# A change to a kernel

A Trainium2 kernel in Tile. Each change is traced through the code before it is run; then its result is given, and at the end why.

## The inputs

From the reference program:

~~~python
D_MODEL = 2048
BATCH = 1
SEQ = 512
DEPTH = 1
MIX_WIDTH = D_MODEL
ATTN_HEADS = 8
HEAD_DIM = 128
ATTN_WIDTH = ATTN_HEADS * HEAD_DIM
LRU_HEADS = 8
LRU_WIDTH = MIX_WIDTH - ATTN_WIDTH
LRU_BLOCK = LRU_WIDTH // LRU_HEADS
CONV_WIDTH = 4
LRU_C = 8.0
D_FF = 4 * D_MODEL
Q_BLOCK = 128
N_MOD = 6
IN_COLS = 3 * ATTN_WIDTH + 2 * LRU_WIDTH
EPS = 1e-6
kernel_name = "hymba_stickbreak_rglru_sqrelu_adaln"
_drawn_inputs = setup_inputs
def setup_inputs(seed: int = 0) -> dict:
    key = jax.random.key(seed)
    ks = jax.random.split(key, 24)
    f32 = jnp.float32
    nrm = lambda k, shape, s: jax.random.normal(k, shape, f32) * s
    u = jax.random.uniform(ks[11], (DEPTH, LRU_WIDTH), f32, 0.9, 0.999)
    a_base = u ** (1.0 / LRU_C)
    lru_lambda = jnp.log(a_base) - jnp.log1p(-a_base)
    return {
        "x": nrm(ks[0], (BATCH, SEQ, D_MODEL), 1.0),
        "c": nrm(ks[1], (BATCH, D_MODEL), 1.0),
        "w_ada": nrm(ks[2], (DEPTH, D_MODEL, N_MOD * D_MODEL), 0.5 * D_MODEL ** -0.5),
        "b_ada": nrm(ks[3], (DEPTH, N_MOD * D_MODEL), 0.02),
        "g_norm_mix": 1.0 + nrm(ks[4], (DEPTH, D_MODEL), 0.02),
        "w_in": nrm(ks[5], (DEPTH, D_MODEL, IN_COLS), D_MODEL ** -0.5),
        "w_conv": nrm(ks[6], (DEPTH, CONV_WIDTH, LRU_WIDTH), CONV_WIDTH ** -0.5),
        "b_conv": nrm(ks[7], (DEPTH, LRU_WIDTH), 0.02),
        "w_rg_a": nrm(ks[8], (DEPTH, LRU_HEADS, LRU_BLOCK, LRU_BLOCK), LRU_BLOCK ** -0.5),
        "b_rg_a": nrm(ks[9], (DEPTH, LRU_WIDTH), 0.02),
        "w_rg_x": nrm(ks[10], (DEPTH, LRU_HEADS, LRU_BLOCK, LRU_BLOCK), LRU_BLOCK ** -0.5),
        "b_rg_x": nrm(ks[12], (DEPTH, LRU_WIDTH), 0.02),
        "lru_lambda": lru_lambda,
        "g_attn_out": 1.0 + nrm(ks[13], (DEPTH, ATTN_WIDTH), 0.02),
        "g_lru_out": 1.0 + nrm(ks[14], (DEPTH, LRU_WIDTH), 0.02),
        "w_out": nrm(ks[15], (DEPTH, MIX_WIDTH, D_MODEL), MIX_WIDTH ** -0.5),
        "g_norm_mlp": 1.0 + nrm(ks[16], (DEPTH, D_MODEL), 0.02),
        "w_mlp_in": nrm(ks[17], (DEPTH, D_MODEL, D_FF), D_MODEL ** -0.5),
        "w_mlp_out": nrm(ks[18], (DEPTH, D_FF, D_MODEL), D_FF ** -0.5),
        "g_norm_final": 1.0 + nrm(ks[19], (D_MODEL,), 0.02),
    }
def setup_inputs(seed=0):
    import zlib
    import numpy as np
    out = dict(_drawn_inputs(seed))
    spreads = {}
    factors = {'g_norm_mix': 8.0,
     'b_conv': 4.353,
     'b_rg_a': 37.388,
     'b_rg_x': 30.725,
     'g_attn_out': 105.027,
     'g_lru_out': 111.875,
     'g_norm_mlp': 17.925,
     'g_norm_final': 24.5}
    for name, (base, spread) in spreads.items():
        noise = np.random.default_rng([zlib.crc32(name.encode()), seed]).standard_normal(out[name].shape)
        drawn = base * np.exp(spread * noise) if base else spread * noise
        out[name] = __import__('jax').numpy.asarray(drawn.astype(out[name].dtype))
    for name, factor in factors.items():
        out[name] = (out[name] * factor).astype(out[name].dtype)
    return out
~~~

## The kernel

This version passes the check below. Parts that the changes do not touch are left out, as marked.

~~~python
import itertools
import math
from contextlib import ExitStack
import concourse.bass as bass
import concourse.tile as tile
from concourse import bass_isa
from concourse import mybir
from concourse._compat import with_exitstack
F32 = mybir.dt.float32
F32R = mybir.dt.float32r
AF = mybir.ActivationFunctionType
ALU = mybir.AluOpType
PSUM = bass.MemoryType.PSUM
P = 128
S = 512
D = 2048
NK = D // P
HEADS = 8
AW = 1024
DFF = 8192
EPS = 1e-6
QSCALE = 128.0 ** -0.5
C_BADA = 0
C_GMIX = 96
C_GMLP = 112
C_GFIN = 128
C_GATT = 144
C_GLRU = 152
C_CONV = 160
C_BCONV = 192
C_BRA = 200
C_BRX = 208
C_LAM = 216
NPK = 224
SH1, SC1, GT1, SH2, SC2, GT2 = range(6)
URGENT = 150
EVAC = 88
PAD, SHIFT = 8, 16
BUFS = {"cb": 2, "a": 64, "ga": 2, "n": 5}
COLS = {
# ... lines 41 to 43 left out
STAGES = {
# ... lines 45 to 49 left out
BANKS = ["mm"] * 4 + ["z"] * 3 + ["o"]
BANKS2 = ["o"] + ["z"] * 3 + ["mm"] * 4
PBUFS = {"mm": 4, "z": 3, "o": 1}
# ... lines 53 to 66 left out
):
    nc = tc.nc
    sp = ctx.enter_context(tc.tile_pool(name="sp", bufs=1))
    region = {}
    pools, split_tag = {}, itertools.cycle(["w4"] * 4 + ["w5"])
    def stage(name):
        side, tags = STAGES[name]
        for tag in [t for t, (_, _, s) in pools.items() if s == side]:
            del pools[tag]
        region[side].close()
        pool = region[side].enter_context(tc.tile_pool(name=name, bufs=1, reuse_waits="tile", side=side))
        for tag, bufs in tags.items():
            pools[tag] = pool, bufs, side
            new(tag)
    pp = ctx.enter_context(tc.tile_pool(name="pp", bufs=1, space=PSUM))
    dp = ctx.enter_context(tc.tile_pool(name="dp", bufs=1, space=bass.MemoryType.DRAM))
    count = [0]
    def T(tag, dt=F32, cols=None):
        return new(next(split_tag) if tag == "w4" else tag, dt, cols)
    def new(tag, dt=F32, cols=None):
        count[0] += 1
        pool, bufs = (sp, BUFS[tag]) if tag in BUFS else pools[tag][:2]
        return pool.tile([P, cols or COLS[tag]], dt, tag=tag, name=f"{tag}_{count[0]}", bufs=bufs)
    def bank(tag):
        count[0] += 1
        return pp.tile([P, S], F32, tag=tag, name=f"ps_{tag}_{count[0]}", bufs=PBUFS[tag])
    def const(cols, name, dt=F32):
        return sp.tile([P, cols], dt, tag=name, name=name)
    act = nc.scalar.activation
    stt = nc.vector.scalar_tensor_tensor
    tt = nc.vector.tensor_tensor
    mm = nc.tensor.matmul
    def f32(ap):
        return ap.bitcast(F32)
    def low(out, full, high):
        tt(out=out, in0=full, in1=f32(high), op=ALU.subtract)
    def split(full, tag):
        h = T(tag, F32R)
        act(h, full, AF.Copy)
        lo = T(tag, F32R)
        low(lo, full, h)
        return h, lo
    vec = const(NPK, "vec")
    ones, ntri, nones_r = const(P, "ones"), const(P, "ntri", F32R), const(P, "nones_r", F32R)
    top = ctx.enter_context(tc.tile_pool(name="top", bufs=1, side="right"))
    cmask, eps, gm2 = const(P, "cmask"), const(1, "eps"), const(NK, "gm2")
    nspl, spe, shb = const(HEADS, "nspl"), const(HEADS, "spe"), const(2 * HEADS, "shb")
    mods, gm1, spl = (top.tile([P, n], F32, tag=t, name=t) for n, t in ((96, "mods"), (NK, "gm1"), (HEADS, "spl")))
# ... lines 115 to 123 left out
    def col(base, j):
        return vec[:, base + j : base + j + 1]
# ... lines 126 to 149 left out
    def later(ins):
        return tc.keep_in_program_order(ins)
    def mod(m, j):
        return mods[:, m * NK + j : m * NK + j + 1]
    class Rows:
        def __init__(self, *ms):
            self.todo = [(m * NK + j, q) for m in ms for j in range(NK) for q in range(2)]
            self.tiles = {}
        def load(self, n, tags):
            queue = nc.sync if tags is MID else nc.sync if tags is LATE else nc.sync
            for _ in range(n):
                if self.todo and tags:
                    i, q = self.todo.pop(0)
                    t = T(next(tags))[:, :1024]
                    later(queue.dma_start(t, w_adaT[i * P : (i + 1) * P, q * 1024 : (q + 1) * 1024]))
                    self.tiles[i, q] = t
# ... lines 166 to 186 left out
    MID = itertools.cycle(["x"])
    LATE = itertools.cycle(["x", "tt"])
    tags2 = [MID]
    def weights(src, tag=None, urgent=URGENT, pin=False):
        n = src.shape[-1] if len(src.shape) == 2 else src.shape[1] * src.shape[2]
        with tc.high_priority(offset=urgent):
# ... lines 193 to 205 left out
    class Half:
        def __init__(self, ap, tok):
            self.ap, self.tok = ap, tok
        def __getitem__(self, at):
            assert at[1] == self.tok
            return self.ap
    def mm3(out, wh, wl, ah, al, start, stop, pin=False, **kw):
        first = mm(out, wh, ah, start=start, stop=False, **kw)
        if pin:
            later(first)
        mm(out, wh, al, start=False, stop=False, **kw)
        mm(out, wl, ah, start=False, stop=stop, **kw)
    def blk(o):
        return slice(o * P, (o + 1) * P)
    class Lane:
        def __init__(self):
            self.queue, self.wait = [], 0.0
        def add(self, *gens):
            self.queue += gens
        def next(self):
            if not self.queue:
                return False
            try:
                self.wait += next(self.queue[0]) or 0.0
            except StopIteration:
                self.queue.pop(0)
            return True
        def run(self, dt):
            self.wait -= dt
            while self.wait <= 1e-6 and self.next():
                pass
            if not self.queue:
                self.wait = max(self.wait, 0.0)
        def drain(self):
            while self.next():
                pass
            self.wait = 0.0
    bg, bgl, bg2 = Lane(), Lane(), Lane()
    def tick(dt=1.0):
        for lane in (bg, bgl, bg2):
            lane.run(dt)
    def ending(load, step, ks, done, dt=0.5):
        w = [load(k) for k in ks]
        for o in range(4):
            for k, w_ in zip(ks, w):
                step(k, w_, [o])
            done(o)
            tick(dt)
    def group(banks, ks, src, operand, done, begun=(0, None)):
        def step(k, w, os=range(4)):
            for o in os:
                mm3(banks[o], w[0][:, blk(o)], w[1][:, blk(o)], *operand(k), k == ks[0], k == ks[-1])
        for i, k in enumerate(ks[:-2]):
            if i == begun[0] and begun[1]:
                begun[1]()
            step(k, weights(src(k)))
            tick()
        ending(lambda k: weights(src(k)), step, ks[-2:], done)
    def rnorm(*args):
        return list(rnorm_steps(*args))[1]
    def rnorm_steps(accs, n, ptag, tok=slice(0, S), r=None):
        m = T("n")[:, tok]
        if ptag is None:
# ... lines 269 to 284 left out
        tt(out=m, in0=m, in1=r, op=ALU.mult)
        stt(out=m, in0=m, scalar=-0.5, in1=r, op0=ALU.mult, op1=ALU.mult)
        stt(out=r, in0=m, scalar=1.5, in1=r, op0=ALU.add, op1=ALU.mult)
        yield r_
    def add_square(acc, src, tmp, first):
        if first:
            act(acc, src, AF.Square)
        else:
            act(tmp, src, AF.Square)
            tt(out=acc, in0=acc, in1=tmp, op=ALU.add)
    XR, XG = 3 * AW, 4 * AW
    acc = T("n")
    xs, xhl, hT = {}, {}, {}
    def load_x(k):
        xs[k] = T("a")
        with tc.high_priority(offset=XPRI):
            ins = nc.sync.dma_start(xs[k], xT[blk(k), :])
            if k == 0:
                later(ins)
        add_square(acc, xs[k], T("n"), k == 0)
    def prep1(k, tags):
        rows.row(SC1, k, tags)
        g = gm1[:, k : k + 1]
        stt(out=g, in0=mod(SC1, k), scalar=1.0, in1=col(C_GMIX, k), op0=ALU.add, op1=ALU.mult)
        h, lo = T("a", F32R), T("a", F32R)
        act(h, xs[k], AF.Copy, scale=g)
        stt(out=lo, in0=xs[k], scalar=g, in1=f32(h), op0=ALU.mult, op1=ALU.subtract)
        xhl[k] = h, lo
    def prep2(k):
        rows.row(SH1, k, EARLY)
        t = xs[k]
        stt(out=t, in0=t, scalar=gm1[:, k : k + 1], in1=r1, op0=ALU.mult, op1=ALU.mult)
        h, lo = T("a", F32R), T("a", F32R)
        act(h, t, AF.Identity, bias=mod(SH1, k))
        stt(out=lo, in0=t, scalar=mod(SH1, k), in1=f32(h), op0=ALU.add, op1=ALU.subtract)
        hT[k] = (h, lo)
    def copy(i, out, src):
        if i % 2:
            act(out, src, AF.Copy)
        else:
            nc.vector.tensor_copy(out, src)
    AHEAD, XPRI = 3, 42
    def weights1(k, halves=(0, 1)):
        return [weights(w_in[blk(k), XR + i * 512 : XR + (i + 1) * 512], tag="a", urgent=min(k * 28, URGENT), pin=True) for i in halves]
    RPRI = 250
    EARLY = itertools.cycle(["x", "tt"] * 3 + ["x"])
# ... lines 331 to 370 left out
    def src_v(k, h0, n):
        return w_in[blk(k), 2 * AW + h0 * P : 2 * AW + (h0 + n) * P]
    def qk_evac(bs, h0, os=range(4)):
        for b in os:
            h, lo = T("a", F32R), T("a", F32R)
            s = QSCALE if b < 2 else 1.0
            with tc.high_priority(offset=EVAC):
                act(h, bs[b], AF.Copy, scale=s)
                stt(out=lo, in0=bs[b], scalar=s, in1=f32(h), op0=ALU.mult, op1=ALU.subtract)
            qk[(b // 2, h0 + b % 2)] = (h, lo)
    def v_mm(bs, w, k, os=range(4)):
        (ah, al), (wh, wl) = hT[k], w
        for b in os:
            mm(bs[b], ah[:, blk(b)], wh, start=k == 0, stop=False)
            mm(bs[b], al[:, blk(b)], wh, start=False, stop=False)
            mm(bs[b], ah[:, blk(b)], wl, start=False, stop=k == NK - 1)
    v_tiles = {}
    def v_evac(bs, h0, os=range(4)):
# ... lines 389 to 411 left out
    def qk_group(h0, begun=(0, None)):
        bs = [bank("mm") for _ in range(4)]
        group(bs, range(NK), lambda k: src_qk[blk(k), :, h0 * P : (h0 + 2) * P], lambda k: hT[k], lambda o: qk_evac(bs, h0, [o]), begun)
    def v_group(h0):
        bs = [bank("mm") for _ in range(4)]
        load, step = lambda k: weights(src_v(k, h0, 4)), lambda k, w, os: v_mm(bs, w, k, os)
        for k in range(NK - 2):
            step(k, load(k), range(4))
            tick()
        ending(load, step, range(NK - 2, NK), lambda o: v_evac(bs, h0, [o]))
# ... lines 422 to 431 left out
        tt(out=spl, in0=spl, in1=e, op=ALU.add)
# ... lines 433 to 453 left out
        tt(out=t, in0=t, in1=r1, op=ALU.mult)
# ... lines 455 to 478 left out
        tt(out=y, in0=pi, in1=y, op=ALU.mult)
        yield 0.5
    def scans(os):
# ... lines 482 to 486 left out
        for i, o in enumerate(os):
# ... lines 488 to 491 left out
            yield 0.5
        for i, o in enumerate(os):
            act(m[i], m[i], AF.Sqrt)
        for i, o in enumerate(os):
            y = conv_y[o]
            tt(out=y, in0=m[i], in1=y, op=ALU.mult)
# ... lines 498 to 500 left out
    def lru_out(o0):
        for o in range(o0, o0 + 4):
            act(xg_t[o], xg_t[o], AF.Gelu_apprx_tanh)
        yield 1.0
        for o in range(o0, o0 + 4):
            g = xg_t[o]
            tt(out=g, in0=conv_y[o], in1=g, op=ALU.mult)
            add_square(acc_l, g, T("n"), o == 0)
            yield 1.0
    acc_a = T("n")
    AT = {0: (0, 0), 1: (1, 0), 3: (1, 384), 2: (2, 0)}
    TB = [(0, 512), (512, 512), (1024, 256)]
    def cols(j, t0):
        b, off = AT[j]
        return slice(off + t0 - P * j, off + S - P * j)
    def tcols(j, t0):
        b, off = AT[j]
        return slice(TB[b][0] + off + t0 - P * j, TB[b][0] + off + S - P * j)
    def scores(hd):
        (qh, ql), (kh, kl) = qk[(0, hd)], qk[(1, hd)]
        zb = [bank("z") for _ in range(3)]
        for j in (0, 1, 3, 2):
            out = zb[AT[j][0]][:, cols(j, P * j)]
            mm3(
                out, kh[:, blk(j)], kl[:, blk(j)], qh[:, P * j :], ql[:, P * j :], j != 3, False, pin=j == 0,
                skip_group_check=True,
            )
        e = T("tt")
        for b, v in ((0, slice(0, P)), (1, slice(0, P)), (1, slice(384, S)), (2, slice(0, P))):
            tt(out=zb[b][:, v], in0=zb[b][:, v], in1=cmask, op=ALU.add)
        for b, (o, n) in enumerate(TB):
            act(e[:, o : o + n], zb[b][:, :n], AF.Abs)
        act(e, e, AF.Exp, scale=-1.0)
        act(e, e, AF.Ln, bias=1.0)
        for b, (o, n) in enumerate(TB):
            stt(out=e[:, o : o + n], in0=zb[b][:, :n], scalar=0.0, in1=e[:, o : o + n], op0=ALU.max, op1=ALU.add)
        nh, nl = T("tt", F32R), T("tt", F32R)
        with tc.high_priority(offset=EVAC):
            act(nh, e, AF.Copy)
            low(nl, e, nh)
        return zb, nh, nl
    def shares(zb, nh, nl):
        pin = True
        for part in (nh, nl):
            for j, i in ((j, i) for j in (0, 1, 3, 2) for i in range(j, 4)):
                st = ntri if i == j else nones_r
                ins = mm(
                    zb[AT[j][0]][:, cols(j, P * i)], st, part[:, tcols(i, P * i)], start=False,
                    stop=i == 3 and part is nl, skip_group_check=True,
                )
                if pin:
                    later(ins)
                pin = False
        w = T("tt")
        for b, (o, n) in enumerate(TB):
            act(w[:, o : o + n], zb[b][:, :n], AF.Exp)
        wh, wl = T("tt", F32R), T("tt", F32R)
        act(wh, w, AF.Copy)
        low(wl, w, wh)
        return w, wh, wl
    def values(hd, w, wh, wl):
        ob = bank("o")
        for j in range(4):
            vh, vl = vt[(hd, j)]
            c = tcols(j, P * j)
            mm3(ob[:, P * j :], vh, vl, wh[:, c], wl[:, c], j == 0, j == 3, pin=j == 0)
        o = T("a")
        act(o, ob, AF.Copy)
        add_square(acc_a, o, w[:, :S], hd == 0)
        o_t.append(o)
# ... lines 571 to 585 left out
    def adas(m):
        for j in range(NK):
            if tags2[0] is MID:
                rows2.row(m, j, MID)
                yield pace[0]
            else:
                for q in range(2):
                    rows2.row(m, j, LATE, q)
                    yield pace[0] / 2
        ready.add(m)
    pace = [3.2]
    def ensure(m):
        while m not in ready:
            assert bg2.next()
    mixed = {}
    def mix(k, src, gcol, r):
        stt(out=src, in0=src, scalar=gcol, in1=r, op0=ALU.mult, op1=ALU.mult)
        mixed[k] = split(src, "a")
    def attn_mix():
        r_a = rnorm([acc_a], AW, None)
        yield 2.0
        for o in range(HEADS):
            mix(o, o_t[o], col(C_GATT, o), r_a)
            yield 1.6
    def lru_mix():
        r_l = rnorm([acc_l], AW, None)
        yield 0.93
        for o in range(HEADS):
            mix(HEADS + o, xg_t[o], col(C_GLRU, o), r_l)
            yield 0.42
    def xg_group(o0, tags):
        bs = [bank(t) for t in tags]
        def evac(b):
            t = T("a")
            copy(b, t, bs[b])
            xg_t[o0 + b] = t
        group(bs, range(NK), lambda k: w_in[blk(k), XG + o0 * P : XG + (o0 + 4) * P], lambda k: hT[k], evac)
    bgl.add(lru_shift(), *[conv(o) for o in range(4)])
    bg.add(pair(0))
    qk_group(2)
    bg.drain()
    bg.add(pair(2))
    bg2.add(adas(GT1), adas(SC2), adas(SH2))
    v_group(4)
    bg.drain()
    pace[0] = 1.6
    def recurrence():
        pace[0] = 3.2
        bgl.add(*[gates(o) for o in range(4)], scans(range(4)), *[conv(o) for o in range(4, 8)])
    qk_group(4, (8, recurrence))
    bg.add(pair(4))
    qk_group(6, (8, lambda: bgl.add(*[gates(o) for o in range(4, 8)], scans(range(4, 8)))))
    bg.drain()
    bg.add(pair(6))
    xg_group(0, BANKS[:4])
    bg.drain()
    bgl.drain()
    bg.add(attn_mix())
    bgl.add(lru_out(0))
    tags2[0] = LATE
    rows2.load(5, LATE)
    xg_group(4, BANKS[4:])
    bg.drain()
    bgl.add(lru_out(4))
    bgl.add(lru_mix())
    x1 = {}
    acc1 = T("n")
    ALL = slice(0, S)
    def product(bs, src, operand, ks, tok, first=None, last=None, held=None, keep=None, each=None, part=None, urgent=URGENT):
        first = ks[0] if first is None else first
        last = ks[-1] if last is None else last
        w = {}
        def chunk(bs, k, os=range(4)):
            (wh, wl), (ah, al) = w[k], operand(k)
            for o in os:
                mm3(
                    bs[o][:, tok], wh[:, blk(o)], wl[:, blk(o)], ah[:, tok], al[:, tok], k == first, k == last,
                    skip_group_check=True,
                )
        for k in ks:
            if held is not None and k in held:
                wh, wl = held[k]
            else:
                wh, wl = weights(src(k), keep and keep.get(k), urgent)
                if keep and k in keep:
                    held[k] = (wh, wl)
            w[k] = wh, wl
            if each is None:
                chunk(bs, k)
                tick()
        if each is not None:
            for o in range(len(bs)):
                for i, k in enumerate(ks):
                    part(o, i)
                    chunk(bs, k, [o])
                    tick(0.25)
                each(o)
    def out_src(g):
        return lambda k: w_out[blk(k), g * 512 : (g + 1) * 512]
    def out_evac(outs, g, tok, held=None):
        for o in range(4):
            k = g * 4 + o
            if k not in x1:
                x1[k] = T("a")
            if held:
                xr_ = held[o // 2][:, o % 2 * S : (o % 2 + 1) * S]
            else:
                xr_ = T("n")
                nc.sync.dma_start(xr_[:, tok], xT[blk(k), tok])
            t = x1[k][:, tok]
            stt(out=t, in0=outs[o], scalar=mod(GT1, k), in1=xr_[:, tok], op0=ALU.mult, op1=ALU.add)
            add_square(acc1[:, tok], t, xr_[:, tok], k == 0)
    A_, L_ = list(range(HEADS)), list(range(HEADS, NK))
    mx = lambda k: mixed[k]
    b0, b1 = [bank(t) for t in BANKS[:4]], [bank(t) for t in BANKS[4:]]
    pace[0] = 2.2
    product(b0, out_src(0), mx, A_, ALL, 0, NK - 1)
    product(b1, out_src(1), mx, A_, ALL, 0, NK - 1)
    bgl.drain()
    pace[0] = 2.2
    product(b0, out_src(0), mx, L_, ALL, 0, NK - 1)
    ensure(GT1)
    out_evac(b0, 0, ALL)
    product(b1, out_src(1), mx, L_, ALL, 0, NK - 1)
    out_evac(b1, 1, ALL)
    b0 = [bank(t) for t in BANKS[:4]]
    product(b0, out_src(2), mx, A_, ALL, last=NK - 1)
    ensure(SC2)
    ensure(SH2)
    stage("sums")
    product(b0, out_src(2), mx, L_, ALL, first=0)
    out_evac(b0, 2, ALL)
    stage("mlp")
    stt(
        out=gm2, in0=mods[:, SC2 * NK : (SC2 + 1) * NK], scalar=1.0, in1=vec[:, C_GMLP : C_GMLP + NK],
        op0=ALU.add, op1=ALU.mult,
    )
    KP = NK // 2
    NG = DFF // 512
    HT = 256
    A, B = slice(0, HT), slice(HT, S)
    q_ = lambda i: slice(i * HT, (i + 1) * HT)
    raw_h, raw_l, fin, fin2, half2, other, sums_ = {}, {}, {}, {}, {}, {}, {}
    partD = [dp.tile([P, 6 * S], F32, name=f"part_{g}") for g in range(NG)]
    sumD = [dp.tile([P, 4 * S], F32, name=f"sum_{g}") for g in range(NG)]
    LAST = NG - 4, NG - 3
    p21D = [dp.tile([P, 2 * S], F32, name=f"p21_{g}") if g in LAST else None for g in range(NG)]
    x1D = [dp.tile([P, S], F32, name=f"x1_{k}") for k in range(NK)]
    x2D = [dp.tile([P, S], F32, name=f"x2_{k}") for k in range(4)]
    def prep_a(r2):
        for k in PAIRED:
            j, c = k % KP, k // KP
            if c == 0:
                fin[j], raw_h[j], raw_l[j] = T("a"), T("a", F32R), T("a", F32R)
            t = T("n")[:, :HT]
            stt(out=t, in0=x1[k][:, A], scalar=gm2[:, k : k + 1], in1=r2[:, A], op0=ALU.mult, op1=ALU.mult)
            h = raw_h[j][:, q_(c)]
            act(h, t, AF.Identity, bias=mod(SH2, k))
            act(fin[j][:, q_(c)], t, AF.Identity, bias=mod(SH2, k))
            stt(out=raw_l[j][:, q_(c)], in0=t, scalar=mod(SH2, k), in1=f32(h), op0=ALU.add, op1=ALU.subtract)
            yield 0.7
    def prep_b(r2):
        for k in BACK:
            j, c = k % KP, k // KP
            if c == 0:
                fin2[j] = T("a")
            t = T("n")[:, :HT]
            stt(out=t, in0=x1[k][:, B], scalar=gm2[:, k : k + 1], in1=r2[:, B], op0=ALU.mult, op1=ALU.mult)
            hl = T("a", F32R)
            act(hl[:, q_(0)], t, AF.Identity, bias=mod(SH2, k))
            act(fin2[j][:, q_(c)], t, AF.Identity, bias=mod(SH2, k))
            stt(out=hl[:, q_(1)], in0=t, scalar=mod(SH2, k), in1=f32(hl[:, q_(0)]), op0=ALU.add, op1=ALU.subtract)
            (half2 if c else other)[j] = hl
            yield 0.8
    def sums():
        for j in range(KP)[::-1]:
            f1, f2 = fin[j], fin2[j]
            s12, s34 = T("n"), T("n")
            tt(out=s12[:, q_(0)], in0=f2[:, q_(0)], in1=f2[:, q_(1)], op=ALU.subtract)
            tt(out=s34[:, q_(0)], in0=f1[:, q_(0)], in1=f2[:, q_(0)], op=ALU.subtract)
            tt(out=s12[:, q_(1)], in0=s12[:, q_(0)], in1=f1[:, q_(0)], op=ALU.subtract)
            tt(out=s34[:, q_(1)], in0=f1[:, q_(1)], in1=s12[:, q_(1)], op=ALU.add)
            sums_[j] = [split(t, "a") for t in (s12, s34)]
            yield 3.0 if j > 4 else 1.0
    def norm3(tok, prep, ptag):
        yield 5.0
        rnorm([acc1], D, ptag, tok, r2)
        yield 0.5
        yield from prep(r2)
    def in_src(f0):
        return lambda k: w_mlp_in[blk(k), f0 : f0 + 512]
    def keep_parts(g, r11, r12, r22, r21, dt=1.0):
        for n, r in enumerate((r11, r12, r22, r21)):
            if g:
                act(r, r, AF.Relu)
            act(r, r, AF.Square)
            if n < 3 or p21D[g]:
                for i, t in enumerate(split(r, "a")):
                    dst = (
                        partD[g].rearrange("p (b f i t) -> p b f i t", b=2, f=3, i=2)[:, :, n, i, :] if n < 3
                        else p21D[g].rearrange("p (b i t) -> p b i t", b=2, i=2)[:, :, i, :]
                    )
                    nc.gpsimd.dma_start(dst, f32(t).rearrange("p (b t) -> p b t", b=2))
            yield dt
        dst = sumD[g].rearrange("p (b n t) -> p b n t", b=2, n=4)
        s1, s2 = T("a"), T("a")
        for n, (out, i0, i1, op) in enumerate((
            (s1, r21, r22, ALU.subtract), (s2, s1, r11, ALU.subtract), (r11, r11, r21, ALU.subtract),
            (r12, r12, s2, ALU.add),
        )):
            tt(out=out, in0=i0, in1=i1, op=op)
            nc.gpsimd.dma_start(dst[:, :, n, :], out.rearrange("p (b t) -> p b t", b=2))
            yield dt
    def hold_parts(g, r11, r12, r22, r21):
        out = {}
        for n, r in (("11", r11), ("12", r12), ("22", r22), ("21", r21)):
            act(r, r, AF.Relu)
            act(r, r, AF.Square)
# ... lines 804 to 807 left out
        for n, o, i0, i1, op in (
            ("s1", s1, r21, r22, ALU.subtract), ("s2", s2, s1, r11, ALU.subtract), ("s3", r11, r11, r21, ALU.subtract),
            ("s4", r12, r12, s2, ALU.add),
        ):
            tt(out=o, in0=i0, in1=i1, op=op)
# ... lines 813 to 815 left out
            elif n == "s4":
                for n, o in (("s2", s2), ("s3", r11), ("s4", r12)):
                    out[n] = split(o, "a")
                    yield 0.8
        for b in range(2):
            pairs[2 * g + b] = {n: tuple(t[:, q_(b)] for t in ts) for n, ts in out.items()}
    def relu_half(bs):
        rs = T("a"), T("a")
        for r, b in zip(rs, bs):
            act(r, b, AF.Relu)
        return rs
    PAIRED = [k for j in range(KP) for k in (j, j + KP)]
    BACK = [k for j in range(KP)[::-1] for k in (j, j + KP)]
    def halves(bs):
        return [b[:, q_(i)] for b in bs for i in range(2)]
    def half_product(bs, src, operand, ks, held, keep={}):
        for k in ks:
            wh, wl = held[k] if k in held else weights(src(k), keep.get(k, "w4"))
            if k in keep:
                held[k] = wh, wl
            ah, al = operand(k)
            for o, out in enumerate(halves(bs)):
                mm3(
                    out, wh[:, blk(o)], wl[:, blk(o)], ah, al, k == ks[0] and o % 2 == 0, k == ks[-1],
                    skip_group_check=True,
                )
            tick()
    def mixed_half(tok):
        return lambda k: [t[:, tok] for t in mixed[k]]
    def h2_half(tok):
        def of(k):
            j, c = k % KP, k // KP
            if tok.start == 0:
                return raw_h[j][:, q_(c)], raw_l[j][:, q_(c)]
            side = half2 if c else other
            while j not in side:
                assert bg.next()
            return side[j][:, q_(0)], side[j][:, q_(1)]
        return of
    r2 = T("n")
    order = A_ + L_
    x3 = [T("ts") for _ in range(2)]
    for i, t in enumerate(x3):
        nc.sync.dma_start(
            t.rearrange("p (b t) -> p b t", b=2),
            xT[(12 + 2 * i) * P : (14 + 2 * i) * P, :].rearrange("(b p) t -> p b t", p=P),
        )
    b2 = [bank("z") for _ in range(2)]
    held = {}
    half_product(b2, out_src(3), mixed_half(A), order, held, dict(zip(order[8:], ["w3"] * 3 + ["w4"] * 5)))
    out_evac(halves(b2), 3, A, x3)
    b2 = [bank("mm") for _ in range(2)]
    for k in range(12):
        nc.gpsimd.dma_start(x1D[k], x1[k])
    bg.add(norm3(A, prep_a, "o"))
    half_product(b2, out_src(3), mixed_half(B), order[::-1], held)
    bg.drain()
    with tc.high_priority(offset=URGENT):
        out_evac(halves(b2), 3, B, x3)
    for k in range(12, NK):
        nc.gpsimd.dma_start(x1D[k], x1[k])
    b2 = [bank("z"), bank("mm")]
    bg.add(norm3(B, prep_b, "z"), sums())
    held = {}
    half_product(b2, in_src(0), h2_half(A), PAIRED, held, dict(zip(PAIRED[6:], ["w3"] * 3 + ["ts"] * 2 + ["w4"] * 5)))
    r11, r12 = relu_half(b2)
    b2 = [bank("o"), bank("mm")]
    half_product(b2, in_src(0), h2_half(B), BACK, held)
    r21, r22 = relu_half(b2)
    bg.add(keep_parts(0, r11, r12, r22, r21, 0.7))
    SETW, SETE = 200, 330
    def operands(src):
        with tc.high_priority(offset=SETW):
            r = T("raw")
            nc.sync.dma_start(r.rearrange("p (c f) -> p c f", c=2), src)
            t = T("ts")
            tt(
                out=t[:, : 2 * HT].rearrange("p (a b) -> p a b", a=2),
                in0=r[:, HT : 3 * HT].rearrange("p (a b) -> p a b", a=2),
                in1=r[:, q_(0)].unsqueeze(1).broadcast_to([P, 2, HT]), op=ALU.add,
            )
            h, lo = T("w3", F32R), T("w3", F32R)
            act(h, r[:, HT:], AF.Copy)
            tt(out=t[:, q_(2)], in0=t[:, q_(0)], in1=r[:, q_(2)], op=ALU.add)
            tt(out=t[:, q_(3)], in0=t[:, q_(2)], in1=r[:, q_(3)], op=ALU.add)
            low(lo, r[:, HT:], h)
            out = {n: (h[:, q_(i)], lo[:, q_(i)]) for i, n in enumerate(("11", "22", "21"))}
            h, lo = T("w4", F32R), T("w4", F32R)
            act(h, t, AF.Copy)
            low(lo, t, h)
            for i, n in enumerate(("t1", "t3", "t2", "t4")):
                out[n] = h[:, q_(i)], lo[:, q_(i)]
        return out
    PRODUCTS = [("11", "11"), ("s2", "t2"), ("12", "21"), ("s3", "t3"), ("s1", "t1"), ("s4", "22"), ("22", "t4")]
    turn = itertools.cycle(["z"] * 3 + ["mm"] * 4 + ["o"])
    loaded = [None]
    def strassen(src, acts, after=None, pre=None, before=None, js=range(8), at=0):
        bs = [bank(next(turn)) for _ in PRODUCTS]
        if pre:
            n, ts = pre
            with tc.high_priority(offset=SETE):
                for b, t in zip(bs, ts):
                    act(b, t, AF.Copy)
                for b, t in zip(bs[5:], load_pre(n, (5, 6), nc.scalar)):
                    act(b, t, AF.Copy)
        for n_, j in enumerate(js):
            if before and n_ == at:
                loaded[0] = before()
            w, a = operands(src(j)), acts(j)
            for b, (an, wn) in zip(bs, PRODUCTS):
                (ah, al), (wh, wl) = a[an], w[wn]
                for i in range(2):
                    out, st = b[:, q_(i)], j == js[0] and i == 0 and not pre
                    kw = dict(skip_group_check=True)
                    mm(out, wh[:, blk(i)], ah, start=st, stop=False, **kw)
                    mm(out, wh[:, blk(i)], al, start=False, stop=False, **kw)
                    mm(out, wl[:, blk(i)], ah, start=False, stop=j == js[-1], **kw)
            if after:
                after(j)
            tick()
        return bs
    def combine(bs, c, u, u2, u3):
        p1, p6, p2, p7, p5, p3, p4 = bs
        act(c, p1, AF.Copy)
        tt(out=u2, in0=p6, in1=c, op=ALU.add)
        tt(out=c, in0=p2, in1=c, op=ALU.add)
        tt(out=u3, in0=p7, in1=u2, op=ALU.add)
        tt(out=u, in0=p5, in1=u3, op=ALU.subtract)
        tt(out=u2, in0=p5, in1=u2, op=ALU.subtract)
        tt(out=u2, in0=p3, in1=u2, op=ALU.add)
        tt(out=u3, in0=p4, in1=u3, op=ALU.add)
        return c, u2, u, u3
    def acts_in(j):
        while j not in sums_:
            assert bg.next()
        rh, rl, (s12, s34) = raw_h[j], raw_l[j], sums_[j]
        return {
            "11": (rh[:, q_(0)], rl[:, q_(0)]), "12": (rh[:, q_(1)], rl[:, q_(1)]),
            "22": (half2[j][:, q_(0)], half2[j][:, q_(1)]),
            "s1": (s12[0][:, q_(0)], s12[1][:, q_(0)]), "s2": (s12[0][:, q_(1)], s12[1][:, q_(1)]),
            "s3": (s34[0][:, q_(0)], s34[1][:, q_(0)]), "s4": (s34[0][:, q_(1)], s34[1][:, q_(1)]),
        }
    pairs, loaded_s = {}, {}
    def load_pair(p):
        g, b = p // 2, p % 2
        ts = [T("a", F32R) for _ in range(3)]
        for f, t in enumerate(ts):
            nc.sync.dma_start(f32(t), partD[g][:, (b * 3 + f) * S : (b * 3 + f + 1) * S])
        ss = [T("a", F32R) for _ in range(2)]
        for i, t in enumerate(ss):
            nc.sync.dma_start(f32(t), sumD[g][:, (b * 2 + i) * S : (b * 2 + i + 1) * S])
        loaded_s[p] = ss
        pairs[p] = {n: (t[:, q_(0)], t[:, q_(1)]) for n, t in zip(("11", "12", "22"), ts)}
    def split_pair(p):
        for i, t in enumerate(loaded_s.pop(p)):
            h = T("a", F32R)
            act(h, f32(t), AF.Copy)
            low(t, f32(t), h)
            for n in range(2):
                pairs[p][f"s{2 * i + n + 1}"] = h[:, q_(n)], t[:, q_(n)]
    def acts_out(q):
        p = ORDER[q]
        while p not in pairs:
            assert bg.next()
        return pairs[p]
    NO, NP = 4, DFF // 256
    parts = [
        (0, range(8)), (1, range(8)), (2, range(8)), (3, range(16)), (2, range(8, 16)), (1, range(8, 16)), (0, range(8, 24)),
        (1, range(16, 24)), (2, range(16, 24)), (3, range(16, 28)), (0, range(24, NP)), (1, range(24, NP)), (2, range(24, NP)),
    ]
    final = range(28, NP)
    ORDER = [28, 29, 0, 1, 2, 3, 30, 31] + list(range(4, 28))
    sets = [p for _, ps in parts for p in ps]
    todo = {}
    for q, p in enumerate(ORDER):
        if p < NP - 4:
            use = sets.index(q)
            todo.setdefault(use - 7 - q % 8 + q % 8 * 3 // 2, []).append((load_pair, p))
            todo.setdefault(use - 2, []).append((split_pair, p))
    at = itertools.count(-8)
    def after_set():
        for f, p in todo.get(next(at), []):
            f(p)
    LEAD, ROWS = 3, (2.7, 1.3)
    def ada_late(m):
        def load(i):
            t = T("n")
            tc.keep_in_program_order(nc.sync.dma_start(t, w_adaT[(m * NK + i // 4) * P : (m * NK + i // 4 + 1) * P, i % 4 * S : (i % 4 + 1) * S]))
            return t
        ts = [load(i) for i in range(LEAD)]
        for i in range(4 * NK):
            t, q = ts.pop(0), i % 4
            if i + LEAD < 4 * NK:
                ts.append(load(i + LEAD))
            yield pace[0]
            if q == 0:
                ga = T("ga")
            ins = stt(
                out=t, in0=t, scalar=1.0, in1=cb[q // 2][:, q % 2 * S : (q % 2 + 1) * S], op0=ALU.mult, op1=ALU.mult,
                accum_out=ga[:, q : q + 1],
            )
            tc.keep_in_program_order(ins)
            if q == 3:
                tt(out=ga[:, :2], in0=ga[:, :2], in1=ga[:, 2:4], op=ALU.add)
                stt(
                    out=mod(m, i // 4), in0=ga[:, 0:1], scalar=ga[:, 1:2], in1=col(C_BADA, m * NK + i // 4),
                    op0=ALU.add, op1=ALU.add,
                )
        ready.add(m)
    pace[0] = ROWS[0]
    w_pair = w_mlp_in.rearrange("(c k p) f -> k p c f", c=2, p=P)
    for g in range(1, NG):
        if g == 2:
            bg2.add(ada_late(GT2))
        last = (lambda j: after_set()) if g == NG - 1 else None
        bs = strassen(lambda j: w_pair[j][:, :, g * 512 : (g + 1) * 512], acts_in, last, js=range(KP)[:: -1 if g == 1 else 1])
        with tc.high_priority(offset=SETE):
            r = [T("a") for _ in range(4)]
            q11, q12, q22, q21 = combine(bs, *r)
            rs = q12, q11, q21, q22
        bg.add((keep_parts if g < NG - 2 else hold_parts)(g, *rs))
    pace[0] = ROWS[1]
    bg2.wait += 5.0
    prodD = [[dp.tile([P, S], F32, name=f"prod_{n}_{i}") for i in range(7)] for n in range(NO)]
    w_blocks = w_mlp_out.rearrange("(g c b p) d -> g b p c d", c=2, b=2, p=P)
    x2 = {}
    acc2 = None
    def load_pre(n, js, queue=nc.gpsimd):
        ts = [T("n") for _ in js]
        for t, j in zip(ts, js):
            queue.dma_start(t, prodD[n][j])
        return ts
    def quarters(n, q11, q12, q22, q21):
        for i in range(2):
            for q, o, tok in ((q11, 2, A), (q12, 0, A), (q22, 0, B), (q21, 2, B)):
                yield n * 4 + o + i, tok, q[:, q_(i)]
    yD = [dp.tile([P, S], F32, name=f"y_{i}") for i in range(4)]
    p21 = {}
    nxt = None
    def load_x2(ks, src):
        for k in ks:
            x2[k] = T("a")
            nc.gpsimd.dma_start(x2[k], src[k])
    for i, (n, ps) in enumerate(parts):
        seen = {m for m, _ in parts[: i + 1]}
        left = [m for m, _ in parts[i + 1 :]]
        def before():
            if left and left[0] in seen:
                ensure(GT2)
                return left[0], load_pre(left[0], range(5))
        def after(p, n=n, early=(ps[4],) if n not in left and n < NO - 1 else ()):
            after_set()
            if p in early:
                load_x2(range(n * 4, n * 4 + 4), x1D)
            if i == len(parts) - 1 and p == ps[5]:
                load_x2(range(12, NK), x1D)
        src = lambda q: w_blocks[ORDER[q] // 2][ORDER[q] % 2][:, :, n * 512 : (n + 1) * 512]
        bs = strassen(src, acts_out, after, nxt, before, ps, 12 if i == 3 else 0)
        nxt = loaded[0]
        if n not in left:
            cs = [T("cb"), T("cb")]
            qs = [t[:, j * S : (j + 1) * S] for t in cs for j in range(2)]
            with tc.high_priority(offset=SETE):
                qs = combine(bs, *qs)
            if n == NO - 1:
                for q, d in zip(qs, yD):
                    nc.gpsimd.dma_start(d, q)
                continue
            if acc2 is None:
                acc2 = T("a")
            with tc.high_priority(offset=SETW):
                for k, tok, q in quarters(n, *qs):
                    t = x2[k][:, tok]
                    stt(out=t, in0=q, scalar=mod(GT2, k), in1=t, op0=ALU.mult, op1=ALU.add)
                for k, q in zip(range(n * 4, n * 4 + 4), qs):
                    add_square(acc2, x2[k], q, k == 0)
                    if n == 0:
                        nc.gpsimd.dma_start(x2D[k], x2[k])
        else:
            with tc.high_priority(offset=SETE):
                for j, b in enumerate(bs):
                    t = T("a")
                    copy(j + 1, t, b)
                    nc.gpsimd.dma_start(prodD[n][j], t)
    rf = T("n")
    NF = DFF // P
    final = ORDER[final[0] :]
    last = [p // 2 * 4 + c * 2 + p % 2 for p in final for c in range(2)]
    b4 = [bank(next(turn)) for _ in range(4)]
    ys = [T("n") for _ in range(4)]
    for t, d in zip(ys, yD):
        nc.sync.dma_start(t, d)
    for k, tok, q in quarters(NO - 1, *ys):
        act(b4[k % 4][:, tok], q, AF.Copy)
    for p in final:
        t = T("a", F32R)
        nc.sync.dma_start(f32(t), p21D[p // 2][:, p % 2 * S : (p % 2 + 1) * S])
        p21[p] = t[:, q_(0)], t[:, q_(1)]
    load_x2(range(4), x2D)
    def hid_half(tok):
        def of(f):
            p, c = f // 4 * 2 + f % 2, f // 2 % 2
            h, lo = pairs[p][("11", "12")[c]] if tok.start == 0 else pairs[p]["22"] if c else p21[p]
            return Half(h, tok), Half(lo, tok)
        return of
    def outp_src(g):
        return lambda k: w_mlp_out[blk(k), g * 512 : (g + 1) * 512]
    def mlp_evac(bs, k0, tok, os=None):
        for o in range(len(bs)) if os is None else os:
            k = k0 + o
            t = x2[k][:, tok]
            stt(out=t, in0=bs[o][:, tok], scalar=mod(GT2, k), in1=t, op0=ALU.mult, op1=ALU.add)
    rp = {}
    def square(tok, k):
        q = T("ts" if k < 14 else "cb")
        act(q[:, tok], x2[k][:, tok], AF.Square)
        sq[k] = q
    def sums(tok, k):
        if k == 11:
            rp[tok.start] = bank("z")
        mm(rp[tok.start][:, tok], ones, sq[k][:, tok], start=k == 11, stop=k == NK - 1)
    sq = {11: acc2}
    def norm4(tok):
        rnorm(None, D, rp[tok.start], tok, rf)
        yield 1.0
        for k in range(NK):
            t = x2[k][:, tok]
            stt(out=t, in0=t, scalar=col(C_GFIN, k), in1=rf[:, tok], op0=ALU.mult, op1=ALU.mult)
            (nc.scalar if k % 2 else nc.sync).dma_start(outT[blk(k), tok], t)
            yield 0.7
    held = {}
    tags = ["w4"] * 3 + ["w3"] * 2 + ["w4"] * 2 + ["w3"]
    product(b4, outp_src(3), hid_half(A), last, A, -1, -1, held=held, keep=dict(zip(last, tags)))
    mlp_evac(b4, 12, A)
    for k in range(12, NK):
        square(A, k)
    def part(o, i):
        if o == 0 and i == 3:
            for k in range(11, NK):
                sums(A, k)
            bg.add(norm4(A))
        if o > 0 and i == 3:
            sums(B, 10 + o)
    def each(o):
        mlp_evac(b4, 12, B, [o])
        square(B, 12 + o)
    product(b4, outp_src(3), hid_half(B), last, B, -1, last[-1], held=held, each=each, part=part)
    bg.drain()
    sums(B, 14)
    sums(B, 15)
    bg.add(norm4(B))
    bg.drain()
TABLES = [
    ("natural_log_exp_and_others", {AF.Ln, AF.Exp}),
# ... lines 1170 to 1175 left out
def place_tables(nc):
    block = max(nc.main_func.blocks, key=lambda b: len(b.instructions))
    special = set().union(*(fs for _, fs in TABLES))
    todo = list(block.instructions)
    uses = [(n, i.func) for n, i in enumerate(todo) if i.opcode == "Activation" and i.func in special]
    at, done, before = 0, {}, -1
    while at < len(uses):
        run = lambda fs: next((m for m in range(at, len(uses)) if uses[m][1] not in fs), len(uses))
        name, fs = max(TABLES, key=lambda t: run(t[1]))
        done.setdefault(before, []).append(name)
        at = run(fs)
        before = uses[at - 1][0]
    first = next(n for n, i in enumerate(todo) if i.opcode == "Activation")
    out = []
    for n, i in enumerate(todo):
        if n == first:
            out += [("load", x) for x in done.get(-1, [])]
        out.append(i)
# ... lines 1194 to 1200 left out
    for b in nc.main_func.blocks:
        if b is not block and any(i.name in names for i in b.instructions):
            b.instructions = [i for i in b.instructions if i.name not in names]
    block.instructions = made
def _layout(inputs):
    import numpy as np
    f = lambda n: np.asarray(inputs[n])
    cols = lambda a: a.reshape(-1, P).T
    pk = np.concatenate(
        [
# ... lines 1211 to 1221 left out
def kernel(**inputs):
# ... lines 1223 to 1226 left out
    from concourse.bass_utils import run_bass_kernel_spmd as _run
    nc = _bacc.Bacc("TRN2", target_bir_lowering=False, num_devices=1)
    arrays, args = {}, []
    for name, a in _layout(inputs).items():
        a = _np.ascontiguousarray(a)
        arrays[f"in_{name}_dram"] = a
        args.append(nc.dram_tensor(f"in_{name}_dram", a.shape, _mybir.dt.from_np(a.dtype), kind="ExternalInput").ap())
    args.append(nc.dram_tensor("out_0_dram", (D, S), F32, kind="ExternalOutput").ap())
    with _tile.TileContext(nc) as tc:
        hybrid_layer_kernel(tc, *args)
    place_tables(nc)
# ... lines 1238 to 1240 left out
~~~

## The check

Each version is built for the chip and then run in the instruction-level simulator with its race detector on. The run must end, and the outputs must be finite and agree with the reference within bounds. A version can fail by a data race, a semaphore race, a deadlock, NaN or inf, wrong values, a read of memory that it has not written, or a refusal by the build. The simulator fills memory that was never written with NaN and refuses most reads of bytes that still belong to an earlier tile. Tile gives a tile its slot at its first write; tiles of one tag take their slots in the order in which the code first writes them, while other ready work may be reordered; a deadlock over slots is found when the kernel is built.

## Change 1, to the kernel above

~~~diff
--- before.py
+++ after.py
@@ -722,6 +722,7 @@
     )
     KP = NK // 2
     NG = DFF // 512
+    PLAIN = range(KP)[::-1][:2]
     HT = 256
     A, B = slice(0, HT), slice(HT, S)
     q_ = lambda i: slice(i * HT, (i + 1) * HT)
@@ -757,8 +758,8 @@
             stt(out=hl[:, q_(1)], in0=t, scalar=mod(SH2, k), in1=f32(hl[:, q_(0)]), op0=ALU.add, op1=ALU.subtract)
             (half2 if c else other)[j] = hl
             yield 0.8
-    def sums():
-        for j in range(KP)[::-1]:
+    def sums(js):
+        for j in js:
             f1, f2 = fin[j], fin2[j]
             s12, s34 = T("n"), T("n")
             tt(out=s12[:, q_(0)], in0=f2[:, q_(0)], in1=f2[:, q_(1)], op=ALU.subtract)
@@ -766,7 +767,7 @@
             tt(out=s12[:, q_(1)], in0=s12[:, q_(0)], in1=f1[:, q_(0)], op=ALU.subtract)
             tt(out=s34[:, q_(1)], in0=f1[:, q_(1)], in1=s12[:, q_(1)], op=ALU.add)
             sums_[j] = [split(t, "a") for t in (s12, s34)]
-            yield 3.0 if j > 4 else 1.0
+            yield 2.5 if j < KP - len(PLAIN) else 0.5
     def norm3(tok, prep, ptag):
         yield 5.0
         rnorm([acc1], D, ptag, tok, r2)
@@ -875,14 +876,14 @@
     for k in range(12, NK):
         nc.gpsimd.dma_start(x1D[k], x1[k])
     b2 = [bank("z"), bank("mm")]
-    bg.add(norm3(B, prep_b, "z"), sums())
+    bg.add(norm3(B, prep_b, "z"), sums(range(KP)[::-1][len(PLAIN):]))
     held = {}
     half_product(b2, in_src(0), h2_half(A), PAIRED, held, dict(zip(PAIRED[6:], ["w3"] * 3 + ["ts"] * 2 + ["w4"] * 5)))
     r11, r12 = relu_half(b2)
     b2 = [bank("o"), bank("mm")]
     half_product(b2, in_src(0), h2_half(B), BACK, held)
     r21, r22 = relu_half(b2)
-    bg.add(keep_parts(0, r11, r12, r22, r21, 0.7))
+    bg.add(keep_parts(0, r11, r12, r22, r21, 0.7), sums(PLAIN[::-1]))
     SETW, SETE = 200, 330
     def operands(src):
         with tc.high_priority(offset=SETW):
@@ -907,9 +908,28 @@
                 out[n] = h[:, q_(i)], lo[:, q_(i)]
         return out
     PRODUCTS = [("11", "11"), ("s2", "t2"), ("12", "21"), ("s3", "t3"), ("s1", "t1"), ("s4", "22"), ("22", "t4")]
+    QUADS = [(2, "11", 1, "12", 3), (5, "11", 0, "12", 2), (7, "21", 0, "22", 2), (6, "21", 1, "22", 3)]
     turn = itertools.cycle(["z"] * 3 + ["mm"] * 4 + ["o"])
+    def plain(src, a, bs, first):
+        with tc.high_priority(offset=SETW):
+            r = T("raw")
+            nc.sync.dma_start(r.rearrange("p (c f) -> p c f", c=2), src)
+            h, lo = T("w4", F32R), T("w4", F32R)
+            act(h, r, AF.Copy)
+            low(lo, r, h)
+        for n, *terms in QUADS:
+            for an, q in zip(terms[::2], terms[1::2]):
+                ah, al = a[an]
+                for i in range(2):
+                    out, w = bs[n][:, q_(i)], slice(q * HT + i * P, q * HT + (i + 1) * P)
+                    st = first and i == 0 and an in ("11", "21")
+                    kw = dict(stop=False, skip_group_check=True)
+                    mm(out, h[:, w], ah, start=st, **kw)
+                    mm(out, h[:, w], al, start=False, **kw)
+                    mm(out, lo[:, w], ah, start=False, **kw)
+        tick()
     loaded = [None]
-    def strassen(src, acts, after=None, pre=None, before=None, js=range(8), at=0):
+    def strassen(src, acts, after=None, pre=None, before=None, js=range(8), at=0, side=None):
         bs = [bank(next(turn)) for _ in PRODUCTS]
         if pre:
             n, ts = pre
@@ -918,6 +938,13 @@
                     act(b, t, AF.Copy)
                 for b, t in zip(bs[5:], load_pre(n, (5, 6), nc.scalar)):
                     act(b, t, AF.Copy)
+        if side is not None:
+            x = bank("o")
+            for j in PLAIN:
+                plain(src(j), acts_plain(j), bs + [x], j == js[0])
+            with tc.high_priority(offset=SETE):
+                act(side, x, AF.Copy)
+            js = js[len(PLAIN):]
         for n_, j in enumerate(js):
             if before and n_ == at:
                 loaded[0] = before()
@@ -925,7 +952,7 @@
             for b, (an, wn) in zip(bs, PRODUCTS):
                 (ah, al), (wh, wl) = a[an], w[wn]
                 for i in range(2):
-                    out, st = b[:, q_(i)], j == js[0] and i == 0 and not pre
+                    out, st = b[:, q_(i)], j == js[0] and i == 0 and not pre and (side is None or bs.index(b) in (0, 1, 3, 4))
                     kw = dict(skip_group_check=True)
                     mm(out, wh[:, blk(i)], ah, start=st, stop=False, **kw)
                     mm(out, wh[:, blk(i)], al, start=False, stop=False, **kw)
@@ -934,13 +961,17 @@
                 after(j)
             tick()
         return bs
-    def combine(bs, c, u, u2, u3):
+    def combine(bs, c, u, u2, u3, side=False):
         p1, p6, p2, p7, p5, p3, p4 = bs
         act(c, p1, AF.Copy)
         tt(out=u2, in0=p6, in1=c, op=ALU.add)
         tt(out=c, in0=p2, in1=c, op=ALU.add)
         tt(out=u3, in0=p7, in1=u2, op=ALU.add)
-        tt(out=u, in0=p5, in1=u3, op=ALU.subtract)
+        if side:
+            tt(out=u, in0=u, in1=u3, op=ALU.subtract)
+            tt(out=u, in0=p5, in1=u, op=ALU.add)
+        else:
+            tt(out=u, in0=p5, in1=u3, op=ALU.subtract)
         tt(out=u2, in0=p5, in1=u2, op=ALU.subtract)
         tt(out=u2, in0=p3, in1=u2, op=ALU.add)
         tt(out=u3, in0=p4, in1=u3, op=ALU.add)
@@ -955,6 +986,11 @@
             "s1": (s12[0][:, q_(0)], s12[1][:, q_(0)]), "s2": (s12[0][:, q_(1)], s12[1][:, q_(1)]),
             "s3": (s34[0][:, q_(0)], s34[1][:, q_(0)]), "s4": (s34[0][:, q_(1)], s34[1][:, q_(1)]),
         }
+    def acts_plain(j):
+        rh, rl = raw_h[j], raw_l[j]
+        out = {n: (rh[:, q_(i)], rl[:, q_(i)]) for i, n in enumerate(("11", "12"))}
+        out.update({n: (t[j][:, q_(0)], t[j][:, q_(1)]) for n, t in (("21", other), ("22", half2))})
+        return out
     pairs, loaded_s = {}, {}
     def load_pair(p):
         g, b = p // 2, p % 2
@@ -996,7 +1032,7 @@
     def after_set():
         for f, p in todo.get(next(at), []):
             f(p)
-    LEAD, ROWS = 3, (2.7, 1.3)
+    LEAD, ROWS = 3, (2.7, 1.2)
     def ada_late(m):
         def load(i):
             t = T("n")
@@ -1025,13 +1061,14 @@
     pace[0] = ROWS[0]
     w_pair = w_mlp_in.rearrange("(c k p) f -> k p c f", c=2, p=P)
     for g in range(1, NG):
-        if g == 2:
+        if g == 3:
             bg2.add(ada_late(GT2))
         last = (lambda j: after_set()) if g == NG - 1 else None
-        bs = strassen(lambda j: w_pair[j][:, :, g * 512 : (g + 1) * 512], acts_in, last, js=range(KP)[:: -1 if g == 1 else 1])
+        side = T("a") if g == 1 else None
+        bs = strassen(lambda j: w_pair[j][:, :, g * 512 : (g + 1) * 512], acts_in, last, js=range(KP)[:: -1 if g == 1 else 1], side=side)
         with tc.high_priority(offset=SETE):
-            r = [T("a") for _ in range(4)]
-            q11, q12, q22, q21 = combine(bs, *r)
+            r = [side if side is not None and i == 1 else T("a") for i in range(4)]
+            q11, q12, q22, q21 = combine(bs, *r, side=side is not None)
             rs = q12, q11, q21, q22
         bg.add((keep_parts if g < NG - 2 else hold_parts)(g, *rs))
     pace[0] = ROWS[1]
~~~

### Trace

1. The diff, hunk by hunk.
- `PLAIN = range(8)[::-1][:2]`, that is j = 7, 6.
- `sums(js)` takes its indices as an argument; the yields change.
- The first `bg.add` runs `sums` for j = 5..0 only.
- The second `bg.add` queues `sums(PLAIN[::-1])`, j = 6, 7, behind `keep_parts(0, ...)`.
- `QUADS` and `plain`: one "raw" tile, two "w4" tiles, matmuls into `bs[2]`, `bs[5]`, `bs[6]` and an eighth bank, index 7.
- `strassen(side=...)`: `x = bank("o")`, two plain sets, `act(side, x, AF.Copy)`, `js` cut to 5..0.
- `st` in the Strassen loop: only banks 0, 1, 3, 4 start when `side` is given.
- `combine(side=True)`: two instructions build `u` from `side`.
- `acts_plain` reads `raw_h`, `raw_l`, `other`, `half2`.
- `ROWS[1]` 1.3 to 1.2; `ada_late` starts at g = 3; `side = T("a")` for g = 1, used as `r[1]`.

2. Layout. `src` is `w_pair[j][:, :, g*512:(g+1)*512]`, p c f, so `r` has 1024 columns: quarter 0 = chunk j, columns 0:256 (W0a); quarter 1 = chunk j, 256:512 (W0b); quarter 2 = chunk j+8, 0:256 (W1a); quarter 3 = chunk j+8, 256:512 (W1b). `operands` names `r[:, HT:]` as "11" = W0b, "22" = W1a, "21" = W1b. Activations: A11 = chunk j tokens A, A12 = chunk j+8 tokens A, A21 = `other[j]` (c = 0, tokens B), A22 = `half2[j]`. In `prep_b`, `hl[:, q_(0)]` is high and `hl[:, q_(1)]` low, the order `acts_plain` returns.

3. What does each output of `combine` hold? t1 = W0a+W0b, t3 = W0a+W1a, t2 = W0a+W0b+W1a, t4 = t2+W1b. s1 = A21−A22, s2 = s1−A11, s3 = A11−A21, s4 = A12+s2. `bs` maps to p1, p6, p2, p7, p5, p3, p4 at indices 0..6.
- c = p1+p2 = A11·W0b + A12·W1b.
- u = p5 − (p7+p6+p1). The W0a terms: s1 − s3 − s2 = A21. W0b: s1 − s2 − A11 = 0. W1a: −s3 − s2 = A22. So u = A21·W0a + A22·W1a.
- returned u2 = p3 + p5 − p6 − p1: W0a: s1−s2 = A11; W0b: 0; W1a: s4−s2 = A12.
- returned u3 = p4+p7+p6+p1: W0a: A22+s3+s2 = 0; W0b: A22+s2+A11 = A21; W1a: 0; W1b: A22.

4. Do the `QUADS` land on the right term? Bank 2 (p2, enters c with +): A11·q1 + A12·q3, equal to c. Bank 5 (p3, + in u2): A11·q0 + A12·q2, equal to u2. Bank 6 (p4, + in u3): A21·q1 + A22·q3, equal to u3. Index 7 (`x`): A21·q0 + A22·q2, equal to u. Each of p2, p3, p4 appears in one output only. With `side`, u = side − u3, then u = p5 + u, giving p5 − u3 + side. `r[1]` is the parameter `u` of `combine(bs, c, u, u2, u3)`, so `side` arrives under that name, written by `act(side, x, AF.Copy)` before the read. Both `tt` take one PSUM input at most. The algebra holds.

5. Start flags. `js` = 7..0 for g = 1, so `first` is true at j = 7 only. Bank 2, j = 7: term "11", i = 0, first matmul `start=True` into columns 0:256; i = 1 writes 256:512 without start. The Trainium skill, page "PSUM — Partial Sum Buffer", states that a first matmul clears the written-bits of the whole bank and a later matmul overwrites where the bit is clear and adds where set. So i = 1 overwrites, and "12" adds in both halves. j = 6 adds throughout. Then `js` = 5..0, `js[0]` = 5: banks 0, 1, 3, 4 start at j = 5, i = 0; banks 2, 5, 6 keep adding. The same page says matmuls complete in program order. `stop` comes at j = 0; `x` never gets one, and that page says the last flag has no effect. No partial sum is cleared.

6. Weight slices. `w = q*256 + i*128` reaches at most 3*256+256 = 1024. `COLS` is left out; `operands` writes `act(h, t, AF.Copy)` into "w4" with `t` filled over `q_(0)..q_(3)`, so these tiles span 1024 columns, the width of `r`. `low(lo, r, h)` has the form of `low(lo, t, h)`. In bounds.

7. Can `x = bank("o")` get a slot, with `PBUFS["o"] = 1`? `turn` for g = 1 gives z, z, z, mm, mm, mm, mm: seven banks, no "o". The previous "o" tile is `b2[0]` of the B half product, last read by `relu_half(b2)` before the loop. `x` is last read by `act(side, x, ...)`. For g = 2 `turn` gives o, z, z, z, mm, mm, mm; its "o" waits only on that copy. All eight banks are live during g = 1, which equals 4+3+1.

8. First-write order changes: `bs[2]` (third z) is now written before `bs[0]`, `bs[1]`; `bs[5]`, `bs[6]` before `bs[3]`, `bs[4]`. Earlier holders of z and mm are released by `relu_half`, `out_evac` and `rnorm` in `norm3(B, ..., "z")`, none depending on g = 1. No cycle arises here.

9. Do Python lookups succeed? `acts_plain(7)` needs `other[7]`, `half2[7]`; `h2_half(B)` over `BACK` already forced every j into both. `acts_in(5..0)` force `sums_` through `bg.next()`; `sums(5..0)` is queued ahead. For g = 2, `acts_in(6)`, `acts_in(7)` pull `keep_parts(0)` and `sums(6, 7)` if not yet run; that generator precedes `keep_parts(1)` in the queue. `fin[6..7]`, `fin2[6..7]` are written in `prep_a`, `prep_b` and unchanged until read. The generator object is created before the later `def sums(tok, k)` rebinding.

10. Can tag "a", 64 slots, run out? Live at the start of g = 1: `raw_h`, `raw_l` 16; `half2` 8; `sums_` for six j, 24; `x1` is already stored to `x1D`. That is 48. New: `other[7]`, `other[6]` until the plain matmuls end (2); `fin`, `fin2` for 6, 7 (4); r11..r22 (4); `keep_parts(0)` splits and s1, s2, transient (up to about 4); `side` (1, after `other` is freed). About 62. As `sums(6, 7)` run, each frees 2 and takes 4: steady 56, plus `side` 57, plus `keep_parts(0)` remains if any. But `keep_parts(0)` ends before `sums(6)` in the queue, so 57, then `combine` takes three more: 60, the same as 56 + 4 before. At `sums(7)`: 16+8+28+2+4+1 = 59. Tiles held by left-out code are not visible; the printed count stays within 64, with little margin.

11. "w4" in `plain`: `T("w4")` cycles w4 ×4, w5; one pair per set, as `operands` takes. The `held` weights of the half product are released by matmuls earlier in program order. Slot counts in `STAGES` are left out.

12. `ada_late` at g = 3: 64 steps × 2.7 = 173 ticks; g = 3..15 give 104, the rest runs at 1.2, and `ensure(GT2)` in `before()` forces completion at i = 3 (left[0] = 2 is in `seen`), before the first `mod(GT2, k)` read at i = 10. Tag "n", 5 slots: `ada_late` holds up to 4; it no longer overlaps g = 2, where `sums` could take two. `load_pre(range(5))` follows `ensure`.

13. Weighing. The algebra, start flags and bank count close. The riskiest new access is the accumulation onto banks 2, 5, 6 across the plain and Strassen sets, closed by `bs.index(b) in (0, 1, 3, 4)`. The remaining risk is a slot deadlock on "a", possible but not shown by the count. The forecast is a pass.

Verdict before the run: it passes the check (chance of passing: 77 in 100).

### Result

The version passed the check. It also gave the right result on a Trainium2 chip.

## Why change 1 passed

A near version deadlocked:

~~~text
DeadlockException: Deadlock detected!
Tile a_1738_8653 (needed by I-8654, InstActivation from kernel.py::105) is waiting for a slot of tag 'a' of pool 'sp' (bufs=64); all of that tag's slots are held by a_1395_6587, a_1396_6588, a_1400_6612, a_1401_6613, a_1407_6654, a_1408_6655, a_1414_6684, a_1415_6685, a_1423_6731, a_1424_6732, a_1430_6761, a_1431_6762, a_1437_6791, a_1438_6792, a_1446_6838, a_1447_6839, a_1473_7006, a_1481_7037, a_1491_7085, a_1500_7132, a_1507_7162, a_1516_7209, a_1523_7239, a_1532_7282, a_1535_7304, a_1536_7306, a_1537_7308, a_1538_7310, a_1541_7354, a_1542_7356, a_1543_7358, a_1544_7360, a_1547_7404, a_1548 [cut]
[cut]
~~~

From that version to this one:

~~~diff
--- before.py
+++ after.py
@@ -768,5 +768,5 @@
             tt(out=s34[:, q_(1)], in0=f1[:, q_(1)], in1=s12[:, q_(1)], op=ALU.add)
             sums_[j] = [split(t, "a") for t in (s12, s34)]
-            yield 3.0
+            yield 2.5 if j < KP - len(PLAIN) else 0.5
     def norm3(tok, prep, ptag):
         yield 5.0
@@ -1033,5 +1033,5 @@
         for f, p in todo.get(next(at), []):
             f(p)
-    LEAD, ROWS = 3, (2.7, 1.3)
+    LEAD, ROWS = 3, (2.7, 1.2)
     def ada_late(m):
         def load(i):
@@ -1062,5 +1062,5 @@
     w_pair = w_mlp_in.rearrange("(c k p) f -> k p c f", c=2, p=P)
     for g in range(1, NG):
-        if g == 2:
+        if g == 3:
             bg2.add(ada_late(GT2))
         last = (lambda j: after_set()) if g == NG - 1 else None
~~~

The tightest place was tag "a" (`BUFS` gives 64). The MLP-in loop keeps 56 tiles: `raw_h`/`raw_l` 16, `half2` 8, `sums_` 32. Each `combine` takes four more, freed, through g = 13, only by `keep_parts`, which itself needs slots for `split` and `s1, s2`. While all 56 are held, two groups' four results must never be live together.

The yields in `sums` set when `keep_parts(1)` is traced. Counting ticks by hand (not run) from `bg.add(norm3(B, ...))`: `prep_b` ends at 18.3, g = 1 covers ticks 33 to 40, g = 2 covers 41 to 48.

With `yield 2.5 if j < KP - len(PLAIN) else 0.5`: 18.3 + 15 + 5.6 + 1.0 = 39.9. The lane is empty at tick 40, `keep_parts(1)` ends at tick 47, and the peak is about 62.

With `yield 3.0`: 18.3 + 18 + 5.6 + 6 = 47.9. One step of `keep_parts(1)` precedes the `combine` of g = 2, giving 56 + 4 + 4 = 64. The next `split` needs a 65th slot. The message fits: `a_1738_8653` waits at `act(h, full, AF.Copy)`, 1738 is the number that `count` gives that split at tick 49 when counted on from the last of the listed holders (two tiles per `weights` call with tag "w4", as the spacing of the pairs shows), and the holders begin with 16 tiles in pairs, then 8 single ones.

The limit comes from the code and the message; the check's rule is that tiles of one tag are first written in code order. That deadlock gave no program.

The trace in hindsight. Steps 4, 5 and 7 closed the algebra, the start flags and the banks. Step 10 reached the place that decides, but took its 60 from queue order alone and never ran the lane's ticks. It missed that 60 holds only if `keep_parts(1)` is traced before the `combine` of g = 2; otherwise the count is 64 with a `split` pending. Step 1 noted the yields and no step tested them, so step 13 ranked the start flags above the slots. Steps 6 and 11 rested on the left-out `COLS` and `STAGES`, step 10 on left-out code holding no "a" tiles. The pass settles those doubts.

To carry over. When a change adds work to a paced background generator or alters its yields, sum the yields against the foreground ticks to find where each step is traced. Then count the tag's live tiles at the point where the next group allocates, including the slots that the releasing step itself needs.
